# A change to a kernel

A Trainium2 kernel in Tile for eight cores. Each change is traced through the code before it is run; then its result is given, and at the end why.

## The inputs

From the reference program:

~~~python
D_MODEL = 1024
BATCH = 1
SEQ = 512
DEPTH = 2
N_MIXERS = 2
N_RWKV_LAYERS = (DEPTH + 1) // 2
N_ATTN_LAYERS = DEPTH // 2
RWKV_HEAD_SIZE = 64
RWKV_HEADS = D_MODEL // RWKV_HEAD_SIZE
RWKV_DECAY_LORA = max(32, int(round(1.8 * D_MODEL ** 0.5 / 32)) * 32)
RWKV_AAA_LORA = max(32, int(round(1.8 * D_MODEL ** 0.5 / 32)) * 32)
RWKV_MV_LORA = max(32, int(round(1.3 * D_MODEL ** 0.5 / 32)) * 32)
RWKV_GATE_LORA = max(32, int(round(0.6 * D_MODEL ** 0.8 / 32)) * 32)
RWKV_LN_EPS = 64e-5
ATTN_HEAD_DIM = 64
ATTN_HEADS = D_MODEL // ATTN_HEAD_DIM
DILATION_PAIRS = ((128, 1), (512, 4), (2048, 16))
N_GROUPS = len(DILATION_PAIRS)
BAND_BLOCK = max(w // d for w, d in DILATION_PAIRS)
NUM_BUCKETS = 32
MAX_DISTANCE = max(w for w, _ in DILATION_PAIRS)
NEG_INF = -1e30
D_FF = -(-8 * D_MODEL // (3 * 256)) * 256
RMS_EPS = 1e-6
kernel_name = "hybrid_rwkv7_dilated_attn_trunk"
~~~

The reference program's inputs, by name, type and shape, before any split over the cores:

~~~text
x: bfloat16 [1, 512, 1024]
mix_norm: bfloat16 [2, 1024]
ffn_norm: bfloat16 [2, 1024]
ffn_w_in: bfloat16 [2, 1024, 5632]
ffn_w_out: bfloat16 [2, 2816, 1024]
rwkv_mu: bfloat16 [1, 6, 1024]
rwkv_w_rkv: bfloat16 [1, 3, 1024, 1024]
rwkv_w0: bfloat16 [1, 1024]
rwkv_w1: bfloat16 [1, 1024, 64]
rwkv_w2: bfloat16 [1, 64, 1024]
rwkv_a0: bfloat16 [1, 1024]
rwkv_a1: bfloat16 [1, 1024, 64]
rwkv_a2: bfloat16 [1, 64, 1024]
rwkv_v0: bfloat16 [0, 1024]
rwkv_v1: bfloat16 [0, 1024, 32]
rwkv_v2: bfloat16 [0, 32, 1024]
rwkv_g1: bfloat16 [1, 1024, 160]
rwkv_g2: bfloat16 [1, 160, 1024]
rwkv_k_k: bfloat16 [1, 1024]
rwkv_k_a: bfloat16 [1, 1024]
rwkv_r_k: bfloat16 [1, 1024]
rwkv_ln_w: bfloat16 [1, 1024]
rwkv_ln_b: bfloat16 [1, 1024]
rwkv_w_o: bfloat16 [1, 1024, 1024]
attn_w_qkv: bfloat16 [1, 1024, 9216]
attn_q_gain: bfloat16 [1, 3, 64]
attn_k_gain: bfloat16 [1, 3, 64]
attn_w_o: bfloat16 [1, 1024, 1024]
rel_bias: bfloat16 [32, 48]
~~~

## The kernel

This version passes the check below. Parts that the changes do not touch are left out, as marked.

~~~python
import math
import ml_dtypes
import numpy as np
import concourse.bass as bass
from concourse import mybir
from concourse.kernels.custom_comms import mesh
A8 = ("core_a", "core_b", "hbm")
RG = [list(range(8))]
BF = mybir.dt.bfloat16
F32 = mybir.dt.float32
HF = mybir.dt.float16
AF = mybir.ActivationFunctionType
OP = mybir.AluOpType
AX = mybir.AxisListType
NEG = -1e30
T = 512
AGP, AGR, A2A = "R p f -> S p R f", "R p f -> S (R p) f", "R p S f -> S p R f"
# ... lines 18 to 40 left out
def _constants():
# ... lines 42 to 50 left out
    iu = (q <= c) * 1.0
# ... lines 52 to 55 left out
    cm = np.concatenate([ident, rev, ones, center, o64, r1024, su, iu, sl, i64], 1)
# ... lines 57 to 71 left out
def kernel(tc, ins, outs):
    nc = tc.nc
    V, S, G, PE = nc.vector, nc.scalar, nc.gpsimd, nc.tensor
# ... lines 75 to 78 left out
    cm_d = nc.inline_tensor(cm_np, name="cmat")
    oh_d = nc.inline_tensor(oh_np, name="onehot")
    fm_d = nc.inline_tensor(fm_np, name="fmat")
    id_d = nc.inline_tensor(np.eye(128).astype(np.float16), name="idmat")
    with (
        tc.sbuf_pool(name="sb", bufs=1) as sb,
        tc.psum_pool(name="pp", bufs=8) as pp,
        tc.tile_pool(name="dr", bufs=1, space=bass.MemoryType.DRAM) as dr,
        tc.manual_schedule(engines={mybir.EngineType.Activation, mybir.EngineType.PE, mybir.EngineType.DVE, mybir.EngineType.Pool}),
    ):
        cur = [sb]
        def tl(name, shape, dt=BF, tag=None, bufs=None, pool=None):
            return (pool or cur[0]).tile(shape, dt, name=name, tag=tag or name, bufs=bufs)
        phase = tc.sbuf_pool(name="pa", bufs=1)
        pa = phase.__enter__()
        def ps(name, shape=(128, 512), dt=F32):
            return pp.tile(list(shape), dt, name=name, tag="ps")
        def ld(t, src, eng=None):
            (eng or nc.sync).dma_start(out=t, in_=src)
        def dump(name, ap):
            if DUMP == name:
                n, w = ap.shape[0], ap.shape[1]
                d = tl("dump", [n, w])
                V.tensor_copy(out=d[:], in_=ap)
                nc.sync.dma_start(out=out[0, 0:n, 0:w], in_=d[:])
        def dump2(name, a, b):
            if DUMP == name:
                d = tl("dump", [128, 512])
                V.tensor_copy(out=d[:, 0:256], in_=a)
                V.tensor_copy(out=d[:, 256:512], in_=b)
                nc.sync.dma_start(out=out[0, 0:128, 0:512], in_=d[:])
        HS = [slice(0, 256), slice(256, 512)]
        def table(name):
            S.preload_act_table_set(name)
        LNEXP, TANH, SILU = "natural_log_exp_and_others", "exp_and_others", "silu_and_others"
        table(LNEXP)
# ... lines 115 to 121 stand in the diff
            if i == 2:
                mu = tl("mu", [128, 6, 8], pool=pa)
                ld(mu[:], ins["rwkv_mu"][0].rearrange("a (p k) -> p a k", k=8))
                g0 = tl("g0", [128, 8])
                ld(g0[:], ins["mix_norm"][0].rearrange("(p k) -> p k", k=8))
# ... lines 127 to 132 stand in the diff
        w1, a1, g1 = [tl(n, [128, 8, w], pool=pa) for n, w in (("w1", 64), ("a1", 64), ("g1", 160))]
        wr = tl("wr", [128, 3, 8, 128], pool=pa)
        def load_wr(i):
            ld(wr[:, i], ins["rwkv_w_rkv"][0, i].rearrange("(p k) n -> p k n", k=8))
        load_wr(1)
        for t, n in ((w1, "rwkv_w1"), (a1, "rwkv_a1"), (g1, "rwkv_g1")):
            ld(t[:], ins[n][0].rearrange("(p k) n -> p k n", k=8))
        load_wr(0)
        load_wr(2)
        def load_in(l):
            w = tl(f"wi{l}", [128, 2, 8, 352], pool=sb if l == 0 else None)
            for j in range(2):
                ld(w[:, j], ins["ffn_w_in"][l, :, bass.ds(pid * 352 + 2816 * j, 352)].rearrange("(k p) n -> p k n", p=128))
            return w
        def load_out(l):
            wo = tl(f"wfo{l}", [128, 3, 1024], pool=sb if l == 0 else None)
            for m in range(3):
                n = min(128, 352 - 128 * m)
                ld(wo[0:n, m], ins["ffn_w_out"][l, 128 * m:128 * m + n, :])
            return wo
        names = ("rwkv_w0", "rwkv_a0", "rwkv_k_k", "rwkv_k_a", "rwkv_r_k", "rwkv_ln_w", "rwkv_ln_b")
        vb = tl("vb", [128, 7])
        vf = tl("vecf", [128, 7], F32)
        vec = {n[5:]: vf[:, i:i + 1] for i, n in enumerate(names)}
        for i, n in enumerate(names):
            ld(vb[:, i:i + 1], ins[n][0].rearrange("(p o) -> p o", o=1))
        w2 = tl("w2", [64, 128], pool=pa)
        ld(w2[:], ins["rwkv_w2"][0])
        a2 = tl("a2", [64, 128], pool=pa)
        ld(a2[:], ins["rwkv_a2"][0])
        ld(cm[:], cm_d[:, :])
        gainf = tl("gainf", [128, 3, 8], F32)
        todo = []
        def chore(n):
            for _ in range(n):
                if todo:
                    w, gi, k = todo.pop(0)
                    V.tensor_scalar(out=w[:, :, k], in0=w[:, :, k], scalar1=gainf[:, gi, k:k + 1], scalar2=None, op0=OP.mult)
        def fold(w, gi, eng, ks=range(8)):
            for k in ks:
                eng.tensor_scalar(out=w[:, :, k], in0=w[:, :, k], scalar1=gainf[:, gi, k:k + 1], scalar2=None, op0=OP.mult)
        def const(name, val, dt=F32, shape=(128, 1)):
            t = tl(name, list(shape), dt)
            G.memset(t[:], val)
            return t
        eps6 = const("eps6", 1e-6)
        epsln = const("epsln", 64e-5)
        epskk = const("epskk", 9 * math.log(2.0))
        eps12 = const("eps12", 1e-12)
        one1 = const("one1", 1.0, BF)
        epsr = const("epsr", 1e-6 / 1024, BF, (8, 128))
        rm2 = const("rm2", 1.0, BF, (128, 512))
        G.memset(rm2[:].rearrange("p (c t) -> p c t", t=64)[:, :, 0:1], 0.0)
        cur[0] = pa
        def warm(n):
            scratch = ps("scratch")
            for _ in range(n):
                PE.matmul(scratch[:], rmask[:, 0:128], rmask[:], start=True, stop=True)
        def fill(n):
            scratch = ps("scratch", (128, 256))
            for _ in range(n):
                PE.matmul(scratch[:], rmask[:, 0:128], rmask[:, 0:256], start=True, stop=True)
        gm = tl("gm", [128, 6, 8], F32)
        G.tensor_tensor(out=gm[:], in0=mu[:], in1=g0[:].unsqueeze(1).to_broadcast([128, 6, 8]), op=OP.mult)
        gn = tl("gn", [128, 6, 8], F32)
        G.tensor_tensor(out=gn[:], in0=g0[:].unsqueeze(1).to_broadcast([128, 6, 8]), in1=gm[:], op=OP.subtract)
        g0b = tl("g0b", [128, 8, 64], HF)
        G.tensor_copy(out=g0b[:], in_=g0[:].unsqueeze(2).to_broadcast([128, 8, 64]))
        mub = [tl(f"mub{i}", [128, 8, 64], HF) for i in range(3)]
# ... lines 202 to 220 stand in the diff
            V.tensor_scalar(out=dgs[i][:], in0=idh[:], scalar1=rs0[:, i:i + 1], scalar2=None, op0=OP.mult)
        def flip(i):
            for j in range(2):
                p = trps[i, j] = ps("trp", (128, 4, 128))
                for k in range(4):
                    PE.matmul(p[:, k], xt[i][:, 4 * j + k::8], dgs[i][:], start=True, stop=True)
        def land(i, j):
            o = hT[:, 4 * j:4 * j + 4, 1 + 128 * i:129 + 128 * i]
            if j == 0:
                S.activation(out=o, in_=trps[i, j][:], func=AF.Copy)
# ... lines 231 to 254 stand in the diff
            eng.tensor_scalar(out=t[:, i, k], in0=wr[:, i, k], scalar1=gg[:, i, k:k + 1], scalar2=None, op0=OP.mult)
        def scale_w(i, eng, which=(0, 1)):
            for j in which:
                t, gg = wrs[1 - j], (gn, gm)[j]
                for k in range(8):
                    if eng is S:
                        S.activation(out=t[:, i, k], in_=wr[:, i, k], func=AF.Copy, scale=gg[:, i, k:k + 1])
                    else:
                        eng.tensor_scalar(out=t[:, i, k], in0=wr[:, i, k], scalar1=gg[:, i, k:k + 1], scalar2=None, op0=OP.mult)
        scale_w(1, S, (0,))
        scale_w(1, G, (1,))
        table(TANH)
        ho = tl("ho", [128, 8, 65], HF)
        V.tensor_copy(out=ho[:], in_=hT[:, :, bass.ds(vpid * 64, 65)])
        xx = tl("xx", [128, 8, 64], HF)
        V.tensor_tensor(out=xx[:], in0=ho[:, :, 0:64], in1=ho[:, :, 1:65], op=OP.subtract)
        hog = tl("hog", [128, 8, 64], HF)
        V.tensor_tensor(out=hog[:], in0=ho[:, :, 1:65], in1=g0b[:], op=OP.mult)
        xm = []
        for i in range(3):
            t = tl(f"xm{i}", [128, 8, 64], HF)
# ... lines 276 to 285 stand in the diff
        def lora(parts):
# ... lines 287 to 297 stand in the diff
        V.tensor_scalar(out=hv[:, 1:2], in0=vec["a0"], scalar1=0.5, scalar2=None, op0=OP.mult)
        V.tensor_scalar(out=hv[:, 2:3], in0=vec["k_a"], scalar1=0.5, scalar2=None, op0=OP.mult)
        V.tensor_scalar(out=hv[:, 3:4], in0=vec["k_a"], scalar1=-0.5, scalar2=1.0, op0=OP.mult, op1=OP.add)
        for k in range(8):
            scale_k(0, V, 0, k)
        hwa_s = tl("hwa_s", [64, 2, 64], HF)
        S.activation(out=hwa_s[:, 0], in_=pl[0][0:64, 0], func=AF.Tanh)
        S.activation(out=hwa_s[:, 1], in_=pl[0][0:64, 1], func=AF.Copy)
        sg = tl("sg", [128, 2, 64], F32)
        G.memset(sg[:], 0.0)
        S.activation(out=sg[:, 0], in_=pl[1][:, 0], func=AF.Tanh, scale=0.5)
        S.activation(out=sg[0:32, 1], in_=pl[1][0:32, 1], func=AF.Tanh, scale=0.5)
        hg_s = tl("hg_s", [128, 2, 64], HF)
        V.tensor_scalar(out=hg_s[:], in0=sg[:], scalar1=0.5, scalar2=0.5, op0=OP.mult, op1=OP.add)
        hwa = tl("hwa", [64, 8, 2, 64], HF)
        hgx = tl("hgx", [128, 8, 2, 64], HF)
        hw, ha, hga, hgb = hwa[:, :, 0], hwa[:, :, 1], hgx[:, :, 0], hgx[0:32, :, 1]
        with tc.collective(replica_groups=RG, shared_outs=[hwa[:], hgx[:]], sems=2) as cc:
            pat = "R p a f -> S p R a f"
            incs = [cc.remote_dma_broadcast_einops(d[:], s_[:], remote_sem=cc.sems[i], repeat=pat) for i, (d, s_) in enumerate(((hwa, hwa_s), (hgx, hg_s)))]
            for i, d in enumerate((hwa, hgx)):
                cc.wait_inc(cc.sems[i], incs[i], acquire=[d[:]])
        ex = tl("ex", [128, 8, 66], BF)
        G.memset(ex[:, :, 0:2], 1.0)
        scale_w(2, G)
        token = tl("token", [1, 8], HF)
        first = nc.sync.dma_start(out=token[:], in_=hgx[0:1, 0, 0, 0:8])
        cur[0] = sb
        with tc.issue_after(first.ins if hasattr(first, "ins") else first):
            gains = tl("gains", [128, 3, 8], pool=sb)
            for i, gsrc in enumerate((ins["ffn_norm"][0], ins["mix_norm"][1], ins["ffn_norm"][1])):
                ld(gains[:, i], gsrc.rearrange("(k p) -> p k", p=128))
            wi0 = load_in(0)
            g2a = tl("g2a", [128, 128], pool=pa)
            ld(g2a[:], ins["rwkv_g2"][0, 0:128])
            g2b = tl("g2b", [32, 128], pool=pa)
            ld(g2b[:], ins["rwkv_g2"][0, 128:160])
            xs = tl("xs", [128, 4, 128], pool=pa)
            ld(xs[:], x[:, bass.ds(pid * 128, 128)].rearrange("(i p) d -> p i d", p=128))
            wo0 = tl("wo0", [128, 8, 128], pool=sb)
            ld(wo0[:], ins["rwkv_w_o"][0].rearrange("(k p) n -> p k n", p=128))
            wq = tl("wq", [128, 9, 8, 128])
            for j in range(9):
                ld(wq[:, j], ins["attn_w_qkv"][0, :, bass.ds(pid * 128 + 1024 * j, 128)].rearrange("(k p) n -> p k n", p=128))
        cur[0] = pa
        def copy_s(name, p):
# ... lines 344 to 355 stand in the diff
            PE.matmul(pw[:].rearrange("p (r t) -> p r t", t=64), w2[:], hw, start=True, stop=True)
            pa_ = ps("pa")
            PE.matmul(pa_[:].rearrange("p (r t) -> p r t", t=64), a2[:], ha, start=True, stop=True)
            tw = tl("tw", [128, 512], F32, tag="xt0")
            S.activation(out=tw[:], in_=pw[:], func=AF.Tanh, scale=0.5, bias=hv[:, 0:1])
            ta = tl("ta", [128, 512], HF)
            S.activation(out=ta[:], in_=pa_[:], func=AF.Tanh, scale=0.5, bias=hv[:, 1:2])
            hk["tw"], hk["ta"] = tw, ta
        def lengths():
# ... lines 365 to 376 stand in the diff
        V.tensor_tensor_scan(out=cum[:], data0=rm2[:], data1=ldc[:], initial=0.0, op0=OP.mult, op1=OP.add)
        rnb = tl("rnb", [128, 512], F32)
        S.activation(out=rnb[:], in_=rn[:], func=AF.Ln, scale=float(2 ** 18))
        S.activation(out=rnb[:], in_=rnb[:], func=AF.Exp, scale=-0.5, bias=epskk[:])
        def c3(t):
            return t[:].rearrange("p (c t) -> p c t", t=64)
        S.activation(out=ex[:, :, 2:66], in_=c3(cum), func=AF.Exp)
        e0, e1 = ex[:, :, 1:65], ex[:, :, 2:66]
        e2 = tl("e2", [128, 512], BF)
        S.activation(out=e2[:], in_=cum[:], func=AF.Exp, scale=-1.0)
        lamc = tl("lamc", [128, 8], F32)
        S.activation(out=lamc[:], in_=c3(cum)[:, :, 63], func=AF.Exp)
        r_ = copy_s("rf", pr_)
        pv0 = ps("prkv")
        vat = [0]
        def vstep(n):
# ... lines 393 to 399 stand in the diff
        V.tensor_tensor(out=c3(at), in0=c3(kkn), in1=e0, op=OP.mult)
        av = tl("av", [128, 512], HF)
        V.tensor_scalar(out=av[:], in0=ta[:], scalar1=-0.5, scalar2=-0.5, op0=OP.mult, op1=OP.add)
        bv = tl("bv", [128, 512], HF)
        V.tensor_tensor(out=bv[:], in0=kkn[:], in1=av[:], op=OP.mult)
        bt = tl("bt", [128, 512], BF)
        V.tensor_tensor(out=bt[:], in0=bv[:], in1=e2[:], op=OP.mult)
        rk = tl("rk", [128, 512], HF)
        kco = tl("kco", [128, 512], HF)
        k2 = tl("k2", [128, 512], HF)
        kt = tl("kt", [128, 512], BF)
        rt = tl("rt", [128, 512], BF)
        def make_kt():
            V.tensor_scalar(out=kco[:], in0=ta[:], scalar1=hv[:, 2:3], scalar2=hv[:, 3:4], op0=OP.mult, op1=OP.add)
            V.tensor_tensor(out=k2[:], in0=k_[:], in1=kco[:], op=OP.mult)
            V.tensor_tensor(out=kt[:], in0=k2[:], in1=e2[:], op=OP.mult)
            G.tensor_scalar(out=rk[:], in0=k2[:], scalar1=vec["r_k"], scalar2=None, op0=OP.mult)
            G.tensor_tensor(out=rk[:], in0=rk[:], in1=r_[:], op=OP.mult)
            fold(wi0, 0, G, range(2, 8))
        def make_rt():
            V.tensor_tensor(out=c3(rt), in0=c3(r_), in1=e1, op=OP.mult)
        G.tensor_copy(out=gainf[:], in_=gains[:])
        fold(wi0, 0, G, range(2))
        def hc(hf):
            for c in range(4 * hf, 4 * hf + 4):
                for h in range(2):
                    yield slice(64 * h, 64 * h + 64), slice(64 * c, 64 * c + 64), slice(64 * c - 256 * hf, 64 * c + 64 - 256 * hf)
        def quad(p, lhs, rhs, hf, ll=False, rl=False):
            for a, b, l in hc(hf):
                PE.matmul(p[a, l], lhs[a, l if ll else b], rhs[a, l if rl else b], start=True, stop=True)
        def v3(ap):
            return ap.rearrange("p (c t) -> p c t", t=64)
        def bc(mask, n=8):
            return mask.unsqueeze(1).to_broadcast([128, n, 64])
        def masked(name, hf, pairs, mask, dt=HF):
            p = ps("p" + name)
            for j, (lhs, rhs) in enumerate(pairs):
                quad(p[:, 256 * j:256 * j + 256], lhs, rhs, hf)
            n = 256 * len(pairs)
            t = tl(f"{name}{hf}", [128, n], BF)
            V.tensor_tensor(out=v3(t[:]), in0=v3(p[:, 0:n]), in1=bc(mask, n // 64), op=OP.mult)
            return t
        def tok(name, src, dt=BF):
# ... lines 443 to 447 left out
            S.activation(out=t[:], in_=p[:], func=AF.Copy)
# ... lines 449 to 452 left out
        vstep(3)
        toks["btt"] = tok("btt", bt)
        cp, cq, tT, akT = [0, 0], [0, 0], [0, 0], [0, 0]
        for hf in H2:
            cp[hf] = masked("pN", hf, ((at, bt),), sl)[:]
            cq[hf] = masked("qT", hf, ((bt, at),), su)[:]
        vstep(4)
        for hf in H2:
            t = tl(f"tT{hf}", [128, 256], HF)
            V.tensor_tensor(out=v3(t[:]), in0=v3(cq[hf]), in1=bc(i64, 4), op=OP.add)
            tT[hf] = t[:]
        rbk = [None, None]
        held = {}
        def power(lev, hf):
            n = 512 if lev < 4 else 256
            pp2 = ps("pp2")
            quad(pp2[:, 0:256], cq[hf], cp[hf], hf, True, True)
            if lev < 4:
                quad(pp2[:, 256:512], cp[hf], cq[hf], hf, True, True)
            t = tl(f"npq{hf}", [128, 512], HF, bufs=2)
            S.activation(out=t[:, 0:n], in_=pp2[:, 0:n], func=AF.Copy)
            cp[hf], cq[hf] = t[:, 0:256], t[:, 256:512]
        def absorb(hf):
            pt = ps("pt", (128, 256))
            quad(pt[:], cp[hf], tT[hf], hf, True, True)
            nt = tl(f"nt{hf}", [128, 256], HF, bufs=2)
            V.tensor_tensor(out=nt[:], in0=pt[:], in1=tT[hf], op=OP.add)
            tT[hf] = nt[:]
        for lev in range(5):
            for hf in H2:
                if lev > 0:
                    absorb(hf)
                power(lev, hf)
            if lev == 0:
                vstep(2)
                make_kt()
            if lev == 1:
# ... lines 490 to 495 stand in the diff
            if lev == 3:
                toks["vt"] = tok("vt", v_, HF)
                rbk[0] = masked("rbk", 0, ((bt, rt), (kt, rt)), iu)
        zs = tl("zs", [128, 512], HF)
        pz = ps("pz")
        for hf in H2:
            quad(pz[:, HS[hf]], akT[hf], toks["vt"], hf, True, False)
        S.activation(out=zs[:], in_=pz[:], func=AF.Copy)
        for hf in H2:
            absorb(hf)
        toks["ktt"] = tok("ktt", kt)
        att, vt, btt, ktt = [toks[n] for n in ("att", "vt", "btt", "ktt")]
        W, U0, MT, GT, pNn, py = [[None, None] for _ in range(6)]
        def part_w(hf):
            pW = ps("pW", (128, 256))
            quad(pW[:], tT[hf], att, hf, True, False)
            W[hf] = tl(f"W{hf}", [128, 256], BF)
            S.activation(out=W[hf][:], in_=pW[:], func=AF.Copy)
            pU = ps("pU", (128, 256))
            quad(pU[:], tT[hf], zs, hf, True, False)
            U0[hf] = tl(f"U0{hf}", [128, 256], HF)
            V.tensor_copy(out=U0[hf][:], in_=pU[:])
        def part_m(hf):
            pM = ps("pM", (128, 256))
            quad(pM[:], W[hf], btt, hf, True, False)
            MT[hf] = tl(f"MT{hf}", [128, 256], BF)
            V.tensor_tensor(out=v3(MT[hf][:]), in0=v3(pM[:]), in1=bc(i64, 4), op=OP.add)
            pNn[hf] = ps("pNn", (128, 256))
            for i, (a, b, l) in enumerate(hc(hf)):
                PE.matmul(pNn[hf][a, l], btt[a, b], U0[hf][a, l], start=(i < 2), stop=False, skip_group_check=True)
                PE.matmul(pNn[hf][a, l], ktt[a, b], vt[a, b], start=False, stop=True, skip_group_check=True)
        def part_g(hf):
            pG = ps("pG", (128, 256))
            quad(pG[:], W[hf], rbk[hf], hf, True, True)
            GT[hf] = tl(f"GT{hf}", [128, 256], HF)
            V.tensor_tensor(out=GT[hf][:], in0=pG[:], in1=rt[:, HS[hf]], op=OP.add)
            py[hf] = ps("py", (128, 256))
            for i, (a, b, l) in enumerate(hc(hf)):
                l2 = slice(l.start + 256, l.stop + 256)
                PE.matmul(py[hf][a, l], U0[hf][a, l], rbk[hf][a, l], start=(i < 2), stop=False, skip_group_check=True)
                PE.matmul(py[hf][a, l], vt[a, b], rbk[hf][a, l2], start=False, stop=True, skip_group_check=True)
        def bank(c):
            return c // 4, slice(64 * (c % 4), 64 * (c % 4) + 64)
        st = {}
        def advance(c):
            f, l = bank(c)
            if c > 0:
                for h in range(2):
                    a = slice(64 * h, 64 * h + 64)
# ... lines 545 to 548 left out
        def readout(c):
            f, l = bank(c)
            for h in range(2):
                a = slice(64 * h, 64 * h + 64)
                PE.matmul(py[f][a, l], st[c][a], GT[f][a, l], start=False, stop=True, skip_group_check=True)
        gnt = {}
        def norm_a(hf):
            yb = tl("yb", [128, 256], HF, bufs=2)
            S.activation(out=yb[:], in_=py[hf][:], func=AF.Copy)
            gnt[hf] = yb
        def norm_b(hf):
# ... lines 560 to 562 left out
            S.activation(out=ysq[:], in_=pc[:], func=AF.Square)
            gnt[hf] = (pc, ysq)
        def bonus(hf):
            t = bg[:, HS[hf]]
            V.tensor_tensor(out=t, in0=pb[:, HS[hf]], in1=v_[:, HS[hf]], op=OP.mult)
            V.scalar_tensor_tensor(out=t, in0=t, scalar=vec["ln_b"], in1=gate[:, HS[hf]], op0=OP.add, op1=OP.mult)
        def norm_c(hf):
# ... lines 570 to 573 left out
            V.tensor_tensor(out=yc[:], in0=pc[:], in1=gw[:, HS[hf]], op=OP.mult)
            rl = tl("rl", [128, 256], F32, bufs=2)
            S.activation(out=rl[:], in_=pv[:], func=AF.Ln, bias=epsln[:])
            S.activation(out=rl[:], in_=rl[:], func=AF.Exp, scale=-0.5)
            gnt[hf] = (yc, rl)
        def norm_d(hf):
# ... lines 580 to 583 left out
            V.tensor_tensor(out=yo[:], in0=yn[:], in1=bg[:, HS[hf]], op=OP.add)
# ... lines 585 to 587 left out
        def send(cc, i, *pairs):
            inc = 0
            for dst, src, pat in pairs:
                kw = {"rearrange": pat} if pat == A2A else {"repeat": pat}
                inc += cc.remote_dma_broadcast_einops(dst, src, remote_sem=cc.sems[i], **kw)
            return cc, i, inc, [d for d, _, _ in pairs]
        def recv(sent):
            cc, i, inc, outs = sent
            cc.wait_inc(cc.sems[i], inc, acquire=outs)
# ... lines 597 to 599 left out
        def mix_out(name, hf, ga, w, res):
# ... lines 601 to 604 left out
            V.tensor_tensor(out=t[:], in0=p[:], in1=res, op=OP.add)
            return t
        def square(xr):
            s2 = tl("s2", [128, 256], BF, bufs=2, pool=sb)
            S.activation(out=s2[:], in_=xr[:], func=AF.Square)
# ... lines 610 to 616 left out
        def rstd(hf, sp):
# ... lines 618 to 620 left out
            S.activation(out=rs[:], in_=pr[:], func=AF.Ln, bias=eps6[:])
            S.activation(out=rs[:], in_=rs[:], func=AF.Exp, scale=-0.5)
# ... lines 623 to 646 left out
        def evac(i, o, p):
            if i % 2 == 0:
                S.activation(out=o, in_=p, func=AF.Copy)
            else:
                V.tensor_copy(out=o, in_=p)
        def ffn_out(hf, acts, wo, hook=None):
            snd = big(f"ga{hf}")
            for e in range(4):
                p = ps("pfo", (128, 2, 256))
                for d in range(2):
                    c = 128 * (2 * e + d)
                    for m, (a, n) in enumerate(acts):
                        PE.matmul(p[:, d], wo[0:n, m, c:c + 128], a[0:n], start=(m == 0), stop=(m == 2))
                evac(e, snd[:, 2 * e:2 * e + 2], p[:])
                if e == 1 and hook:
                    hook()
            return snd
        def ffn_sum(name, hf, rcv, res):
            p = ps("pfs", (128, 256))
            for k in range(8):
                PE.matmul(p[:], ident, rcv[:, k], start=(k == 0), stop=(k == 7))
            t = tl(f"xf{name}{hf}", [128, 256], HF)
            V.tensor_tensor(out=t[:], in0=p[:], in1=res[:], op=OP.add)
            return t
        yo, ga = [0, 0], [big(f"ga{hf}") for hf in H2]
        hg, sp = [big(f"hg{hf}") for hf in H2], [tl(f"sp{hf}", [8, 256], pool=sb) for hf in H2]
        bw = block([t[:] for t in ga + hg + sp], 6)
        cc = bw.__enter__()
        gate = tl("gate", [128, 512], HF)
        gw = tl("gw", [128, 512], HF)
        bg = tl("bg", [128, 512], HF)
        part_w(0)
        pg = ps("pg")
        PE.matmul(pg[:].rearrange("p (r t) -> p r t", t=64), g2a[:], hga, start=True, stop=False)
        part_m(0)
        advance(0)
# ... lines 683 to 693 stand in the diff
        readout(3)
# ... lines 695 to 709 stand in the diff
        yo[0] = norm_d(0)
        g0_ = send(cc, 0, (ga[0][:], yo[0][:], AGP))
        norm_a(1)
        fill(2)
        norm_b(1)
        fill(2)
        norm_c(1)
        bonus(1)
        yo[1] = norm_d(1)
        px = ps("px", (128, 512))
        for i in range(4):
            PE.matmul(px[:, 128 * i:128 * i + 128], xs[:, i], ident, start=True, stop=True)
        x0 = tl("x0", [128, 512], HF, pool=sb)
        S.activation(out=x0[:], in_=px[:], func=AF.Copy)
        g1_ = send(cc, 1, (ga[1][:], yo[1][:], AGP))
        recv(g0_)
        fill(9)
        x1, rs, acts, x2, s2 = [[0, 0] for _ in range(5)]
        late = {}
        def rowsum(cc, i, hf, sp):
            late[hf] = send(cc, i, (sp[hf][:], sumrow(s2[hf])[:], AGR))
        x1[0] = mix_out("a", 0, ga[0], wo0, x0[:, HS[0]])
        h0_ = send(cc, 2, (hg[0][:], x1[0][:], AGP))
        s2[0] = square(x1[0])
        fill(6)
        rowsum(cc, 3, 0, sp)
        recv(g1_)
        x1[1] = mix_out("a", 1, ga[1], wo0, x0[:, HS[1]])
        h1_ = send(cc, 4, (hg[1][:], x1[1][:], AGP))
        s2[1] = square(x1[1])
        fill(2)
        recv(h0_)
        g00 = gu_mm(0, hg[0], wi0, lambda: rowsum(cc, 5, 1, sp))
        recv(late[0])
        recv(h1_)
        recv(late[1])
# ... lines 746 to 751 left out
        with tc.issue_after(go.ins if hasattr(go, "ins") else go):
            ffw0 = wi0, load_out(0)
            oh = tl("oh", [33, 3, 512])
            ld(oh[:], oh_d[:, :, :])
            fm = tl("fm", [128, 516], F32)
            ld(fm[:], fm_d[:, :])
            tb = tl("tb", [33, 3, 2])
            G.memset(tb[32:33], 1.0)
            ld(tb[0:32], ins["rel_bias"].rearrange("b (g x) -> b g x", g=3)[:, :, bass.ds(pid * 2, 2)])
            qkg = tl("qkg", [128, 6])
            for h in range(2):
                ld(qkg[64 * h:64 * h + 64, 0:3], ins["attn_q_gain"][0].rearrange("g e -> e g"))
                ld(qkg[64 * h:64 * h + 64, 3:6], ins["attn_k_gain"][0].rearrange("g e -> e g"))
# ... lines 765 to 781 left out
        rcv = [big(f"rcv{hf}") for hf in H2]
        hg2, sp2 = [tl(f"hq{hf}", [128, 8, 256], HF) for hf in H2], [tl(f"sq{hf}", [8, 256]) for hf in H2]
        bf = block([t[:] for t in rcv + hg2 + sp2], 6)
        cc = bf.__enter__()
        r0_ = send(cc, 0, (rcv[0][:], ffn_out(0, acts[0], ffw0[1])[:], A2A))
# ... lines 787 to 791 left out
        for g in range(3):
            S.activation(out=tvs[32 * g:32 * g + 2], in_=p[32 * g:32 * g + 2], func=AF.Copy)
            ld(tvd[:, g], tvs[32 * g:32 * g + 2])
        biasr = tl("biasr", [128, 2, 512], pool=sb)
        bias = tl("bias", [128, 2, 512], pool=sb)
        for h in range(2):
            for g, (o, n) in enumerate(((0, 256), (256, 128), (384, 128))):
                v = tvd[h:h + 1, g, :]
                ld(biasr[:, h, o:o + n], bass.AP(v.tensor, v.offset, [[1, 128], [1, n]]))
# ... lines 801 to 805 left out
        x2[0] = ffn_sum("a", 0, rcv[0], x1[0])
        s2[0] = square(x2[0])
        h0_ = send(cc, 1, (hg2[0][:], x2[0][:], AGP))
        r1_ = send(cc, 3, (rcv[1][:], ffn_out(1, acts[1], ffw0[1], lambda: rowsum(cc, 2, 0, sp2))[:], A2A))
# ... lines 810 to 812 left out
        def finish_a():
            x2[1] = ffn_sum("a", 1, rcv[1], x1[1])
            late["h"] = send(cc, 4, (hg2[1][:], x2[1][:], AGP))
            s2[1] = square(x2[1])
        wo1 = tl("wo1", [128, 8, 128])
        def finish_b():
            rowsum(cc, 5, 1, sp2)
# ... lines 820 to 824 left out
            with tc.issue_after(go.ins if hasattr(go, "ins") else go):
                late["ffw1"] = load_in(1), load_out(1)
                ld(wo1[:], ins["attn_w_o"][0].rearrange("(k p) n -> p k n", p=128))
# ... lines 828 to 834 left out
        def qk_a(hf, g):
# ... lines 836 to 840 left out
            S.activation(out=s1[:], in_=p[:], func=AF.Square)
            held[hf, g] = (p, s1)
        def qk_b(hf, g):
# ... lines 844 to 849 left out
            S.activation(out=l1[:], in_=p2[:], func=AF.Ln, bias=eps12[:])
            S.activation(out=l1[:], in_=l1[:], func=AF.Exp, scale=-0.5)
            for c in range(2):
                V.scalar_tensor_tensor(out=qk[g][c][:, HS[hf]], in0=p[:, c], scalar=qkgf[:, 3 * c + g:3 * c + g + 1], in1=l1[:, c], op0=OP.mult, op1=OP.mult)
        def rcols(hf):
# ... lines 855 to 858 left out
            S.activation(out=o, in_=prc[:], func=AF.Ln, bias=eps6[:])
            S.activation(out=o, in_=o, func=AF.Exp, scale=-0.5)
        def class_rcols():
# ... lines 862 to 866 left out
            S.activation(out=o, in_=prc[:], func=AF.Ln, bias=eps6[:])
            S.activation(out=o, in_=o, func=AF.Exp, scale=-0.5)
# ... lines 869 to 885 left out
        def flip_bias():
            for h in range(2):
                p = ps("pbi")
                PE.matmul(p[:], rev, biasr[:, h], start=True, stop=True)
                V.tensor_copy(out=bias[:, h], in_=p[:])
        def logits(s, h, e):
            a = slice(64 * h, 64 * h + 64)
# ... lines 893 to 904 left out
            for j in range(2):
                z = lo if j == 0 else 0
                o = 256 * j
                V.tensor_tensor_reduce(
                    out=x_[:, o + z:o + 256], in0=p[:, o + z:o + 256], in1=bias[:, h, 256 * s + z:256 * s + 256],
                    scale=-1.0, scalar=-NEG, op0=OP.add, op1=OP.min, accum_out=stat[:, 2 * s, 0, h, 2 * e + j:2 * e + j + 1],
                )
            return x_, lo
        def expo(s, h, e, p, lo):
            x_ = tl("pexp", [128, 512], HF, bufs=3)
            for j in range(2):
                z = 256 * j + (lo if j == 0 else 0)
                S.activation(out=x_[:, z:256 * j + 256], in_=p[:, z:256 * j + 256], func=AF.Exp, scale=-1.0, bias=stat[:, 2 * s, 0, h, 2 * e + j:2 * e + j + 1], accum_out=stat[:, 2 * s, 1, h, 2 * e + j:2 * e + j + 1])
            return x_, lo
        def turn(s, h, e, x_, lo):
            pt_ = ps("ptr", (128, 512), HF)
            for j in range(lo // 128, 4):
                PE.transpose(pt_[:, 128 * j:128 * j + 128], x_[:, 128 * j:128 * j + 128], idh[:])
# ... lines 923 to 927 left out
        def lg(*ii):
            for i in ii:
                L[i] = logits(*U[i])
        def ex(*ii):
            for i in ii:
                L[i] = expo(*U[i], *L[i])
        def tr(*ii):
            for i in ii:
                L[i] = turn(*U[i], *L[i])
        def kp(*ii):
            for i in ii:
# ... lines 939 to 951 left out
        def pv_near():
            for h in range(2):
                hh = slice(64 * h, 64 * h + 64)
# ... lines 955 to 960 left out
        def pv_far(e):
            for h in range(2):
                hh = slice(64 * h, 64 * h + 64)
# ... lines 964 to 1019 left out
        po = [ps("po", (128, 2, 256)) for _ in H2]
# ... lines 1021 to 1032 left out
        V.tensor_copy(out=stat[:, 1].rearrange("p a b c -> p (a b) c"), in_=prm[0][:])
# ... lines 1034 to 1036 left out
        V.tensor_tensor(out=M[:], in0=stat[:, 0, 0], in1=stat[:, 1, 0], op=OP.min)
        ww = tl("ww", [128, 2, 2, 4], F32)
        V.tensor_tensor(out=ww[:].rearrange("p a b c -> p a (b c)"), in0=M[:].rearrange("p b c -> p (b c)").unsqueeze(1).to_broadcast([128, 2, 8]), in1=stat[:, 0:2, 0].rearrange("p a b c -> p a (b c)"), op=OP.subtract)
        S.activation(out=ww[:], in_=ww[:], func=AF.Exp)
        pos = [tl(f"pos{hf}", [128, 2, 256], F32) for hf in H2]
        for hf in H2:
            S.activation(out=pos[hf][:], in_=po[hf][:], func=AF.Copy)
        zz = tl("zz", [128, 2, 2, 4], F32)
        V.tensor_tensor(out=zz[:], in0=ww[:], in1=stat[:, 0:2, 1], op=OP.mult)
        zt = tl("zt", [128, 2, 4], F32)
        V.tensor_tensor(out=zt[:], in0=zz[:, 0], in1=zz[:, 1], op=OP.add)
        V.reciprocal(out=zt[:], in_=zt[:])
        wv = tl("wv", [128, 2, 2, 4], HF)
        V.tensor_tensor(out=wv[:].rearrange("p a b c -> p a (b c)"), in0=ww[:].rearrange("p a b c -> p a (b c)"), in1=zt[:].rearrange("p b c -> p (b c)").unsqueeze(1).to_broadcast([128, 2, 8]), op=OP.mult)
        x3, rs3, acts = [[0, 0] for _ in range(3)]
# ... lines 1052 to 1055 left out
        cc = ba.__enter__()
        gs = []
        oT = [0, 0]
        for hf in H2:
            p = ps("pwb", (128, 2, 256))
            for j in range(2):
                for h in range(2):
                    for b in range(2):
                        PE.matmul(p[64 * h:64 * h + 64, j, 128 * b:128 * b + 128], wv[:, j, h, 2 * hf + b:2 * hf + b + 1].to_broadcast([128, 64]), idh[:], start=True, stop=True)
            oo = tl("oo", [128, 2, 256], HF, bufs=2)
            V.tensor_tensor(out=oo[:], in0=p[:], in1=pos[hf][:], op=OP.mult)
            oT[hf] = tl(f"oT{hf}", [128, 256], HF)
            V.tensor_tensor(out=oT[hf][:], in0=oo[:, 0], in1=oo[:, 1], op=OP.add)
            gs.append(send(cc, hf, (ga[hf][:], oT[hf][:], AGP)))
        dump2("oT", oT[0][:], oT[1][:])
        fill(14)
        hs = []
        for hf in H2:
            recv(gs[hf])
            x3[hf] = mix_out("b", hf, ga[hf], wo1, x2[hf][:])
            hs.append(send(cc, 2 + hf, (hg3[hf], x3[hf][:], AGP)))
            s2[hf] = square(x3[hf])
        rowsum(cc, 4, 0, sp3)
        fill(2)
        recv(hs[0])
        g00 = gu_mm(0, hg3[0], ffw1[0], lambda: rowsum(cc, 5, 1, sp3))
        recv(late[0])
        recv(hs[1])
        recv(late[1])
        ba.__exit__(None, None, None)
        dump2("x3", x3[0][:], x3[1][:])
        xsel = tl("xsel", [128, 4, 128], HF)
        ld(xsel[:].unsqueeze(1), hgt[:, bass.ds(pid // 4, 1), bass.ds((pid % 2) * 4, 4), bass.ds(((pid // 2) % 2) * 128, 128)])
        rs3[0] = rstd(0, sp3[0])
        g00 = gu_ev(0, g00, rs3[0])
        g01 = gu_mm(1, hg3[0], ffw1[0], lambda: second(rs3, sp3))
        acts[0] = [act(0, 0, g00), act(0, 1, gu_ev(1, g01, rs3[0])), gate_up(0, 2, hg3[0], rs3[0], ffw1[0])]
        acts[1] = [gate_up(1, m, hg3[1], rs3[1], ffw1[0]) for m in range(3)]
        CH = tuple((128 * j, 128) for j in range(4))
        fina, finb = [tl(f"fin{j}", [128, 8, 256], BF) for j in range(2)]
        fin = [t[:, :, o:o + 128] for t in (fina, finb) for o in (0, 128)]
        rcv = [tl(f"rc{j}", [128, 8, n], HF) for j, (_, n) in enumerate(CH)]
# ... lines 1098 to 1113 stand in the diff
            p = ps("pfs", (128, w))
            for k in range(w // 128):
                PE.matmul(p[:, 128 * k:128 * k + 128], xsel[:, c // 128 + k], ident, start=(k == 0), stop=False, skip_group_check=True)
            for k in range(8):
                PE.matmul(p[:], ident, rcv[j][:, k], start=False, stop=(k == 7), skip_group_check=True)
# ... lines 1119 to 1125 stand in the diff
        for f in fs:
            recv(f)
        be.__exit__(None, None, None)
        oo_ = out[0].rearrange("(i p) (f j n) -> j f p i n", p=128, f=2, j=2)
        for j, t in enumerate((fina, finb)):
            for b in range(2):
                ld(oo_[j, b], t[:, b::2], (nc.sync, nc.scalar)[b])
        phase.__exit__(None, None, None)
~~~

## The check

Each version is built for the chip and then run in the instruction-level simulator with its race detector on. The run must end, and the outputs must be finite and agree with the reference within bounds. A version can fail by a data race, a semaphore race, a deadlock, NaN or inf, wrong values, a read of memory that it has not written, or a refusal by the build. The simulator fills memory that was never written with NaN and refuses most reads of bytes that still belong to an earlier tile. Tile gives a tile its slot at its first write; tiles of one tag take their slots in the order in which the code first writes them, while other ready work may be reordered; a deadlock over slots is found when the kernel is built.

## Change 1, to the kernel above

~~~diff
--- before.py
+++ after.py
@@ -115,7 +115,6 @@
         rmask = tl("rmask", [128, 512])
         G.memset(rmask[:], 1.0)
         idh = tl("idh", [128, 128], HF)
-        ld(idh[:], id_d[:, :])
         x = ins["x"][0]
         xt = []
         for i in range(4):
@@ -127,6 +126,8 @@
             t = tl(f"xt{i}", [128, 1024], pool=pa)
             ld(t[:], x[128 * i:128 * i + 128, :])
             xt.append(t)
+            if i == 0:
+                ld(idh[:], id_d[:, :])
         cm = tl("cm", [128, 6 * 128 + 256])
         ident, rev, bones, center, o64, r1024 = [cm[:, 128 * i:128 * i + 128] for i in range(6)]
         su, iu, sl, i64 = [cm[:, 768 + 64 * i:832 + 64 * i] for i in range(4)]
@@ -202,19 +203,19 @@
         for i in range(3):
             G.tensor_tensor(out=mub[i][:], in0=g0b[:], in1=mu[:, 3 + i].unsqueeze(2).to_broadcast([128, 8, 64]), op=OP.mult)
         warm(7)
-        ssq = tl("ssq", [128, 4], F32)
+        ssq = tl("ssq", [128, 4, 2], F32)
+        ssqb = [tl(f"ssqb{i}", [128, 1], F32) for i in range(4)]
         rs0 = tl("rs0", [128, 4], F32)
         hT = tl("hT", [128, 8, 513], HF)
         G.memset(hT[:, :, 0:1], 0.0)
         junk = [tl(f"junk{i}", [128, 1024], BF) for i in range(2)]
         def sumsq(i):
-            if i % 2 == 0:
-                S.activation(out=junk[0][:], in_=xt[i][:], func=AF.Square, scale=1.0 / 32, accum_out=ssq[:, i:i + 1])
-            else:
-                V.scalar_tensor_tensor(out=junk[1][:], in0=xt[i][:], scalar=1.0 / 1024, in1=xt[i][:], op0=OP.mult, op1=OP.mult, accum_out=ssq[:, i:i + 1])
+            S.activation(out=junk[0][:, 0:512], in_=xt[i][:, 0:512], func=AF.Square, scale=1.0 / 32, accum_out=ssq[:, i, 0:1])
+            V.scalar_tensor_tensor(out=junk[1][:, 0:512], in0=xt[i][:, 512:1024], scalar=1.0 / 1024, in1=xt[i][:, 512:1024], op0=OP.mult, op1=OP.mult, accum_out=ssqb[i][:])
+            V.tensor_scalar(out=ssqb[i][:], in0=ssqb[i][:], scalar1=1e-6, scalar2=None, op0=OP.add)
         def scales(i):
-            S.activation(out=rs0[:, i:i + 2], in_=ssq[:, i:i + 2], func=AF.Ln, bias=eps6[:])
-            S.activation(out=rs0[:, i:i + 2], in_=rs0[:, i:i + 2], func=AF.Exp, scale=-0.5)
+            S.activation(out=rs0[:, i:i + 1], in_=ssq[:, i, 0:1], func=AF.Ln, bias=ssqb[i][:])
+            S.activation(out=rs0[:, i:i + 1], in_=rs0[:, i:i + 1], func=AF.Exp, scale=-0.5)
         dgs, trps = [None] * 4, {}
         def diag(i):
             dgs[i] = tl(f"dg{i}", [128, 128], HF)
@@ -231,24 +232,24 @@
             else:
                 V.tensor_copy(out=o, in_=trps[i, j][:])
         sumsq(0)
+        scales(0)
         sumsq(1)
-        scales(0)
         diag(0)
+        flip(0)
+        scales(1)
         diag(1)
-        sumsq(2)
-        sumsq(3)
-        flip(0)
         flip(1)
         land(0, 0)
         land(0, 1)
-        scales(2)
-        diag(2)
-        diag(3)
-        flip(2)
-        flip(3)
-        for i in range(1, 4):
-            for j in range(2):
-                land(i, j)
+        for i in (2, 3):
+            sumsq(i)
+            scales(i)
+            diag(i)
+            flip(i)
+            land(i - 1, 0)
+            land(i - 1, 1)
+        land(3, 0)
+        land(3, 1)
         wrs = [tl("wrm", [128, 3, 8, 128], HF), tl("wrn", [128, 3, 8, 128], HF)]
         def scale_k(i, eng, j, k):
             t, gg = wrs[1 - j], (gn, gm)[j]
@@ -276,10 +277,9 @@
             V.tensor_tensor(out=t[:], in0=xx[:], in1=mub[i][:], op=OP.mult)
             V.tensor_tensor(out=t[:], in0=t[:], in1=hog[:], op=OP.add)
             xm.append(t)
-        def mix_proj(p, wm, wn, hooks={}):
-            for k in range(16):
-                w = wn(k) if k < 8 else wm(k - 8)
-                PE.matmul(p, w, hT[:, k % 8, 1:513] if k < 8 else hT[:, k % 8, 0:512], start=(k == 0), stop=(k == 15))
+        def mix_part(p, i, ks, hooks={}):
+            for k in ks:
+                PE.matmul(p[:], wrs[k < 8][:, i, k % 8], hT[:, k % 8, (k < 8):512 + (k < 8)], start=(k == 0), stop=(k == 15))
                 if k + 1 in hooks:
                     hooks[k + 1]()
         pl = [ps("pl", (128, 2, 64)) for _ in range(2)]
@@ -287,11 +287,8 @@
             for o, n, t, w, c in ((0, 64, xm[0], w1, 0), (1, 64, xm[1], a1, 0), (2, 128, xm[2], g1, 0), (3, 32, xm[2], g1, 128))[parts]:
                 for k in range(8):
                     PE.matmul(pl[o // 2][0:n, o % 2], w[:, k, c:c + n], t[:, k], start=(k == 0), stop=(k == 7))
-        def project(i, hooks={}):
-            p = ps("prkv")
-            mix_proj(p[:], lambda k: wrs[0][:, i, k], lambda k: wrs[1][:, i, k], hooks)
-            return p
-        pk_ = project(1, {8: lambda: lora(slice(0, 2)), 13: lambda: lora(slice(2, 4))})
+        pk_ = ps("prkv")
+        mix_part(pk_, 1, range(14), {8: lambda: lora(slice(0, 2)), 13: lambda: lora(slice(2, 4))})
         V.tensor_copy(out=vf[:], in_=vb[:])
         hv = tl("hv", [128, 4], F32)
         V.tensor_scalar(out=hv[:, 0:1], in0=vec["w0"], scalar1=0.5, scalar2=None, op0=OP.mult)
@@ -344,12 +341,14 @@
             t = tl(name, [128, 512], HF)
             S.activation(out=t[:], in_=p[:], func=AF.Copy)
             return t
+        mix_part(pk_, 1, range(14, 16))
+        for k in range(4):
+            scale_k(0, V, 1, k)
         k_ = copy_s("kf", pk_)
         kks = tl("kks", [128, 512], HF)
         V.tensor_scalar(out=kks[:], in0=k_[:], scalar1=vec["k_k"], scalar2=None, op0=OP.mult)
         sq = tl("sq", [128, 512], BF)
         V.tensor_tensor(out=sq[:], in0=kks[:], in1=kks[:], op=OP.mult)
-        scale_w(0, V, (1,))
         hk = {}
         def rates():
             pw = ps("pw")
@@ -365,12 +364,16 @@
             pk = ps("pk")
             PE.matmul(pk[:], bones, sq[:], start=True, stop=True)
             hk["pk"] = pk
-        pr_ = project(0, {2: rates, 5: lengths})
+        rates()
         tw, ta = hk["tw"], hk["ta"]
         table(LNEXP)
         c0 = 0.5 * math.exp(-0.5)
         ldc = tl("ldc", [128, 512], F32, tag="xt1")
         V.tensor_scalar(out=ldc[:], in0=tw[:], scalar1=-c0, scalar2=-c0, op0=OP.mult, op1=OP.add)
+        for k in range(4, 8):
+            scale_k(0, V, 1, k)
+        pr_ = ps("prkv")
+        mix_part(pr_, 0, range(16), {4: lengths})
         rn = tl("rn", [128, 512], F32)
         V.tensor_scalar(out=rn[:], in0=hk["pk"][:], scalar1=1e-24, scalar2=None, op0=OP.max)
         cum = tl("cum", [128, 512], F32, tag="xt2")
@@ -393,7 +396,7 @@
             for k in range(vat[0], min(16, vat[0] + n)):
                 PE.matmul(pv0[:], wrs[k < 8][:, 2, k % 8], hT[:, k % 8, (k < 8):512 + (k < 8)], start=(k == 0), stop=(k == 15))
             vat[0] += n
-        vstep(5)
+        vstep(2)
         kkn = tl("kkn", [128, 512], HF)
         V.tensor_tensor(out=kkn[:], in0=kks[:], in1=rnb[:], op=OP.mult)
         at = tl("at", [128, 512], BF)
@@ -490,6 +493,7 @@
                 vstep(2)
                 make_rt()
             if lev == 2:
+                vstep(3)
                 v_ = copy_s("vf", pv0)
                 for f in H2:
                     akT[f] = masked("akT", f, ((kt, at),), su)[:]
@@ -683,11 +687,11 @@
         part_w(1)
         PE.matmul(pg[:].rearrange("p (r t) -> p r t", t=64), g2b[:], hgb, start=False, stop=True)
         S.activation(out=gate[:], in_=pg[:], func=AF.Copy)
+        S.activation(out=gw[:], in_=pg[:], func=AF.Copy, scale=vec["ln_w"])
         advance(1)
         part_g(0)
         advance(2)
         readout(1)
-        rbk[1] = masked("rbk", 1, ((bt, rt), (kt, rt)), iu)
         part_m(1)
         advance(3)
         readout(2)
@@ -695,15 +699,15 @@
         norm_a(0)
         pb = ps("pb")
         PE.matmul(pb[:], bones, rk[:], start=True, stop=True)
-        V.tensor_scalar(out=gw[:], in0=gate[:], scalar1=vec["ln_w"], scalar2=None, op0=OP.mult)
+        rbk[1] = masked("rbk", 1, ((bt, rt), (kt, rt)), iu)
         advance(4)
         norm_b(0)
+        bonus(0)
         advance(5)
         norm_c(0)
         part_g(1)
         advance(6)
         readout(4)
-        bonus(0)
         readout(5)
         readout(6)
         readout(7)
@@ -1098,16 +1102,18 @@
         be = block([t[:] for t in rcv] + fin, 8)
         cc = be.__enter__()
         wo = ffw1[1]
-        def piece(j):
+        snds = [tl(f"snd{j}", [128, 8, w], HF) for j, (_, w) in enumerate(CH)]
+        def piece(j, ii=range(4)):
             c, w = CH[j]
-            snd = tl(f"snd{j}", [128, 8, w], HF)
-            for i in range(4):
+            snd = snds[j]
+            for i in ii:
                 p = ps("pfo", (128, 2, w))
                 for m in range(3):
                     a, n = acts[i // 2][m]
                     PE.matmul(p[:], a[0:n, 128 * (i % 2):128 * (i % 2) + 128], wo[0:n, m].rearrange("p (f c) -> p f c", f=2)[:, :, c:c + w], start=(m == 0), stop=(m == 2))
                 evac(i, snd[:, 2 * i:2 * i + 2], p[:])
-            return send(cc, j, (rcv[j][:], snd[:], A2A))
+            if ii[-1] == 3:
+                return send(cc, j, (rcv[j][:], snd[:], A2A))
         def total(j):
             recv(es[j])
             c, w = CH[j]
@@ -1119,7 +1125,9 @@
             xo = tl(f"xo{j}", [128, w], BF)
             V.tensor_copy(out=xo[:], in_=p[:])
             return send(cc, 4 + j, (fin[j], xo[:], AGP))
-        es, fs = [piece(j) for j in range(3)], []
+        piece(0, (0, 1))
+        piece(1, (0, 1))
+        es, fs = [piece(0, (2, 3)), piece(1, (2, 3)), piece(2)], []
         fs.append(total(0))
         es.append(piece(3))
         fs += [total(j) for j in (1, 2, 3)]
~~~

### Trace

1. The hunks in order.
 - The `idh` load moves into the `xt` loop, after `xt0`.
 - `ssq` becomes [128,4,2] and four `ssqb` tiles appear. `sumsq` splits each row block between ScalarE and VectorE, and `scales` takes one column.
 - The sumsq/scales/diag/flip/land order changes (`trp` tiles, tag "ps").
 - `mix_proj`/`project` become `mix_part`. `pk_` gets k 0..13 early and k 14..15 after the collective.
 - The VectorE scaling of `wrs[0][:,0]` is split 4 + 4. `rates` runs before the `pr_` group, and `lengths` is its hook at 4.
 - `vstep(5)` becomes `vstep(2)`, with `vstep(3)` added at level 2.
 - `gw` is made on ScalarE from `pg`. `rbk[1]` and `bonus(0)` move.
 - `snds` is allocated up front, and pieces 0 and 1 are halved.

2. Is `idh` written before it is read? `ld(idh[:], id_d[:, :])` runs at i = 0 of the load loop. The first printed reader is `diag`'s `in0=idh[:]`, later in the text; `warm(7)` reads only `rmask`. The tile has one writer ahead of every reader, so this closes.

3. `sumsq(0)`: ScalarE squares columns 0..511 with scale 1/32, so the sum is Σx²/1024 into `ssq[:, 0, 0:1]`. VectorE computes (x/1024)·x over columns 512..1023 into `ssqb[0]`, then adds 1e-6.
 `scales(0)` computes Ln(1·ssq + ssqb), then Exp(-0.5·). That is rsqrt(mean + 1e-6), the same quantity as before.
 The second column of `ssq` is never written. Is it ever read? `in_=ssq[:, i, 0:1]` takes only column 0, so no NaN comes from it.
 The bias is a [128,1] fp32 operand, as `eps6` was. Both VectorE inputs start at partition 0, so the different-quadrant hang is out. The in-place `tensor_scalar` follows the accumulator write on the same engine. The Trainium skill warns that such a read without a wait can be stale, but these are pool tiles whose dependencies Tile tracks and guards.

4. Order of the first phase. Trips: sumsq(0), scales(0), sumsq(1), diag(0), flip(0), scales(1), diag(1), flip(1), land(0,*). Then i = 2: sumsq, scales, diag, flip, land(1,*). Then i = 3: the same with land(2,*), and land(3,*) last.
 Each `rs0[:, i:i+1]` is written before `diag(i)`, and `dgs[i]` before `flip(i)`. All of 0..3 × 2 land once. At most four `trp` tiles await a copy at a time, plus one scratch, within eight slots. No engine waits on a later item of its own list: VectorE's land(1,1) needs flip(1), which needs diag(1), issued earlier.

5. `mix_part(pk_, 1, range(14), ...)`. k = 0: `wrs[True]` = `wrs[1]`, hT columns 1..512, start. k = 7: then lora(0:2). k = 8: `wrs[0]`, hT columns 0..511. k = 12: then lora(2:4). k = 13 ends with no stop. Later k = 14, 15 use `wrs[0][:,1,6]` and `[:,1,7]`, and 15 has stop.
 This matches the old wn/wm choice. `wrs[0][:,1]` is written by `scale_w(1, G, (1,))`.
 Can something clear the bits of `pk_` in between? A `first_mm` clears only its own bank and quadrants. The tiles written in between are the two `pl` tiles, in other slots, and a live tile keeps its bank. `copy_s("kf", pk_)` follows k = 15, so nothing reads a partial sum.

6. `pr_` group: the wrn half for i = 0 is written by `scale_k(0, V, 0, k)` for k 0..7. The wrm half is j = 1, `wrs[0]` with `gm`, k 0..3 then 4..7, both before `mix_part(pr_, 0, range(16), ...)`. All sixteen operands exist.
 Is there a cycle? VectorE's `ldc` stands before scaling 4..7 and waits for `tw`; `tw` waits for `pw`. `rates` now stands on the PE before any `pr_` matmul, so `pw` needs no VectorE scaling of k 4..7. It needs only `w2`, the gathered `hwa` and `hv`. The gather is fed by `pl`, whose matmuls lie before. PE k = 12..15 then wait on VectorE, which waits on nothing later.
 `lengths` needs `sq`, written earlier. `rn` reads `hk["pk"]` after the hook has run. No cycle.
 Slots: `pk_`, `pw`, `pa_`, `pr_`, `pk` and `pv0` are at most six with `pl` released. `tw` on tag "xt0" takes 2048 bytes, which is `xt0`'s size, and `xt0`'s last read is flip(0).

7. `pv0`: 2+3+4+2+2 = 13 before level 2, and +3 = 16 there, with k = 15 carrying the stop. `v_ = copy_s("vf", pv0)` is the next line, so the sum is complete. The old total was also 16, and the first write and release of `pv0` keep their places among the "ps" tiles.

8. `gw` is `AF.Copy` with `scale=vec["ln_w"]`, an fp32 [128,1] slice of `vf`, from PSUM to SBUF. Is that legal on ScalarE? `scale_w` uses the same operand form, and the Trainium skill's ScalarE page gives scale as an immediate or a per-partition pointer. `vf` is filled long before. The `pg` group closes with the `g2b` matmul just above. `gate` still exists for `bonus`.

9. `rbk[1]` moves below `pb`. Its reader is `part_g(1)`, which comes after norm_c(0). `part_m(1)` uses W, btt, U0, ktt and vt, not `rbk`. `part_g(0)` reads `rbk[0]`, made at level 3. No read precedes the write.
 `bonus(0)` needs `pb`, `v_` and `gate`, all earlier. It writes half 0 of `bg`, read in norm_d(0).

10. Could the new "ps" order deadlock? Printed tiles from part_w(0): pW0, pU0, pg, pM0, pNn0, pW1, pU1, pG0, py0, pM1, pNn1, pb, prbk, pc0, pv, pG1, py1, scratch, pc1, scratch, pv. Parts of `advance`, `norm_b` and `norm_c` are left out, so this list rests on the printed names.
 Taking slots in strict rotation is the harshest reading. Then prbk follows pNn0, whose last use is by advance(3), earlier. py1 follows py0, read by norm_a(0), earlier. The second scratch follows pb, whose last reader is `bonus(1)`. VectorE reaches `bonus(1)` after the printed `yc` multiply, which needs pc1 and `gw`, both ahead of that scratch. The printed lines show no cycle, and live tiles stay below eight.

11. The ending. The `snds` tiles are the same four tags and sizes, now created before the loop; a slot is taken at first write.
 `piece(0, (0, 1))` has `ii[-1]` = 1, so it evacuates thirds 0..3 of `snd0`'s eight and sends nothing. `piece(1, (0, 1))` does the same.
 Then piece(0,(2,3)) writes 4..7 and sends on semaphore 0, piece 1 sends on 1, and `piece(2)` with `range(4)[-1]` = 3 sends on 2. piece(3) follows total(0) as before. Each semaphore has one send and one wait, through `recv(es[j])`, and the sends keep their order.
 "Thirds" above is a slip: 0..3 are indices on the eight-wide axis. All eight are written before the send.

12. Space: four `ssqb` tiles and a slightly wider `ssq` add little over 128 bytes per partition. The total cannot be formed from the printed lines.

13. No fault was found. The riskiest new access is the late pair k = 14, 15 into `pk_`, closed by `mix_part(pk_, 1, range(14, 16))` standing before `copy_s("kf", pk_)`, in a bank that nothing else starts a group in. The remaining doubt is slot order through the left-out lines of step 10. The forecast is a pass.

Verdict before the run: it passes the check (chance of passing: 88 in 100).

### Result

The version passed the check.

## Why change 1 passed

A near version read memory that it had not written, or went out of bounds:

~~~text
concourse.bass_interp.WorkerFailure: Worker process crashed during simulation: 1 (exit code 1), 2 (exit code 1), 3 (exit code 1), 4 (exit code 1), 5 (exit code 1), 6 (exit code 1), 7 (exit code 1), 8 (exit code 1)
Worker 1 raised RuntimeError: Attempt to read data for sbuf tensor wrm_275 (id: 50) accessed memory that's uninitialized
(The other workers' errors are in this exception's `raised`, and on stderr.)
~~~

From that version to this one:

~~~diff
--- before.py
+++ after.py
@@ -366,6 +366,4 @@
             hk["pk"] = pk
         rates()
-        pr_ = ps("prkv")
-        mix_part(pr_, 0, range(16), {4: lengths})
         tw, ta = hk["tw"], hk["ta"]
         table(LNEXP)
@@ -375,4 +373,6 @@
         for k in range(4, 8):
             scale_k(0, V, 1, k)
+        pr_ = ps("prkv")
+        mix_part(pr_, 0, range(16), {4: lengths})
         rn = tl("rn", [128, 512], F32)
         V.tensor_scalar(out=rn[:], in0=hk["pk"][:], scalar1=1e-24, scalar2=None, op0=OP.max)
~~~

The weakest place is the weight operand read by `mix_part(pr_, 0, range(16), {4: lengths})`. For k of 8 and above, `wrs[k < 8][:, i, k % 8]` is `wrs[0]`, the tile named "wrm". So k = 8 to 11 read channels 0 to 3 of row i = 0, and k = 12 to 15 read channels 4 to 7.

The change splits the old `scale_w(0, V, (1,))`. Channels 0 to 3 are scaled before `copy_s("kf", pk_)`, and channels 4 to 7 only after `ldc`. The `pr_` group stands below that second loop, so all eight channels are written first, and Tile orders those writes before the matmuls.

The near version put the `pr_` group directly after `rates()`, above `for k in range(4, 8)`. In program order k = 12 to 15 then read before any write, so no earlier write existed for Tile to wait on. The message names `wrm_275`, uninitialized; the first bad read is likely `wrs[0][:, 0, 4]` at k = 12, since rows 1 and 2 have their own earlier `scale_w` calls.

The rule comes from the check and the message: memory never written may not be read by these matmuls. On a chip the near version would multiply whatever those bytes held (not run).

The trace in hindsight. The forecast was right. Step 6 decided it: it finds both halves of the channel scaling "before `mix_part(pr_, 0, range(16), ...)`", which is exactly the order the near version broke.

Two details are false. Step 6 says `pw` needs "`w2`, the gathered `hwa` and `hv`": the matmul takes `w2[:]` and `hw`; `hv[:, 0:1]` is the bias of the later Tanh into `tw`. Step 12's "little over 128 bytes" is 128 with slots padded to 32 bytes: four `ssqb` at 32, while `ssq` grows from 16 to 32 bytes inside one unit.

Step 13 names the `pk_` pair as riskiest; the near run points to `pr_`. Step 10 rested on left-out lines of `advance`, `norm_b` and `norm_c`; the pass settles its slot doubt for the build.

To carry over. When a loop that prepares an operand is split and part of it is moved later, list which indices each consumer reads and check that every one is written above it in program order; Tile cannot make a read wait for a write that the code places after it.
